# Start-up of the first normalisation: first token block of x loaded in two column halves, first gain row broadcast across partitions through the tensor engine

A Trainium2 kernel in raw Bass, reviewed for correctness before it was run.

## The reference

~~~python
import jax, jax.numpy as jnp
from jax import lax
import numpy as np
D_MODEL = 1024
BATCH = 1
SEQ = 256
DEPTH = 2
N_DENSE = (DEPTH + 1) // 2
N_MOE = DEPTH // 2
MLA_HEADS = 8
MLA_NOPE = 64
MLA_ROPE = 32
MLA_QK = MLA_NOPE + MLA_ROPE
MLA_V = 64
MLA_Q_RANK = D_MODEL // 4
MLA_KV_RANK = D_MODEL // 4
ROPE_BASE = 10000.0
Q_BLOCK = 128
GLA_HEADS = 4
GLA_DK = 64
GLA_DV = 128
GLA_GATE_RANK = 16
GLA_TAU = 16.0
GLA_CHUNK = 16
POOL_WINDOWS = (2, 4, 8, 16)
POOL_GROUP = 128
POOL_WIDTH = 4 * POOL_GROUP
N_BRANCH = 3
BRANCH_WIDTH = 512
D_FF = 2816
N_EXPERTS = 8
TOP_K = 2
D_EXPERT = 1408
EPS = 1e-6
IN_SPLITS = (MLA_Q_RANK, MLA_KV_RANK, MLA_ROPE,
             GLA_HEADS * GLA_DK, GLA_HEADS * GLA_DK, GLA_HEADS * GLA_DV, GLA_GATE_RANK, GLA_HEADS * GLA_DV,
             POOL_WIDTH, N_BRANCH * D_MODEL)
D_IN = sum(IN_SPLITS)
kernel_name = 'hybrid_mla_gla_pool_gated_moe'
def rms_norm(x, g):
    xf = x.astype(jnp.float32)
    y = xf * lax.rsqrt(jnp.mean(xf * xf, axis=-1, keepdims=True) + EPS)
    return (y * g.astype(jnp.float32)).astype(x.dtype)
def rope(x, positions):
    half = x.shape[-1] // 2
    inv_freq = ROPE_BASE ** (-jnp.arange(half, dtype=jnp.float32) / half)
    ang = positions.astype(jnp.float32)[..., None] * inv_freq
    cos = jnp.cos(ang)[:, :, None, :]
    sin = jnp.sin(ang)[:, :, None, :]
    xf = x.astype(jnp.float32)
    x1, x2 = xf[..., :half], xf[..., half:]
    return jnp.concatenate([x1 * cos - x2 * sin, x2 * cos + x1 * sin], axis=-1).astype(x.dtype)
def causal_block_attention(q, k, v):
    B, S, H, Dq = q.shape
    nb = S // Q_BLOCK
    scale = Dq ** -0.5
    key_pos = jnp.arange(S)
    q_blocks = q.reshape(B, nb, Q_BLOCK, H, Dq).transpose(1, 0, 2, 3, 4)
    def one_block(args):
        i, qb = args
        s = jnp.einsum('bqhd,bkhd->bhqk', qb, k, preferred_element_type=jnp.float32) * scale
        q_pos = i * Q_BLOCK + jnp.arange(Q_BLOCK)
        s = jnp.where(key_pos[None, :] <= q_pos[:, None], s, -jnp.inf)
        p = jax.nn.softmax(s, axis=-1).astype(v.dtype)
        return jnp.einsum('bhqk,bkhv->bqhv', p, v)
    o = lax.map(one_block, (jnp.arange(nb), q_blocks))
    return o.transpose(1, 0, 2, 3, 4).reshape(B, S, H, v.shape[-1])
def mla_branch(c_q, c_kv, k_rope, positions, g_cq, w_uq, g_ckv, w_ukv, g_qk_q, g_qk_k):
    B, S, _ = c_q.shape
    q = (rms_norm(c_q, g_cq) @ w_uq).reshape(B, S, MLA_HEADS, MLA_QK)
    kv = (rms_norm(c_kv, g_ckv) @ w_ukv).reshape(B, S, MLA_HEADS, MLA_NOPE + MLA_V)
    k_nope, v = kv[..., :MLA_NOPE], kv[..., MLA_NOPE:]
    k_r = jnp.broadcast_to(k_rope[:, :, None, :], (B, S, MLA_HEADS, MLA_ROPE))
    k = jnp.concatenate([k_nope, k_r], axis=-1)
    q = rms_norm(q, g_qk_q)
    k = rms_norm(k, g_qk_k)
    q = jnp.concatenate([q[..., :MLA_NOPE], rope(q[..., MLA_NOPE:], positions)], axis=-1)
    k = jnp.concatenate([k[..., :MLA_NOPE], rope(k[..., MLA_NOPE:], positions)], axis=-1)
    o = causal_block_attention(q, k, v)
    return o.reshape(B, S, MLA_HEADS * MLA_V)
def gla_branch(q, k, v, gate_lr, out_gate, w_gate_up, b_gate, g_out):
    B, S, _ = q.shape
    N, C, H = S // GLA_CHUNK, GLA_CHUNK, GLA_HEADS
    f32 = jnp.float32
    log_a = jax.nn.log_sigmoid((gate_lr @ w_gate_up + b_gate).astype(f32)) / GLA_TAU
    qc = q.astype(f32).reshape(B, N, C, H, GLA_DK) * (GLA_DK ** -0.5)
    kc = k.astype(f32).reshape(B, N, C, H, GLA_DK)
    vc = v.astype(f32).reshape(B, N, C, H, GLA_DV)
    bc = jnp.cumsum(log_a.reshape(B, N, C, H, GLA_DK), axis=2)
    causal = jnp.tril(jnp.ones((C, C), dtype=bool))[None, None, :, :, None, None]
    diff = bc[:, :, :, None] - bc[:, :, None, :]
    decay = jnp.exp(jnp.where(causal, diff, -jnp.inf))
    attn = jnp.einsum('bnijhd,bnjhd->bnhij', qc[:, :, :, None] * decay, kc)
    o_intra = jnp.einsum('bnhij,bnjhv->bnihv', attn, vc)
    b_last = bc[:, :, -1]
    q_dec = qc * jnp.exp(bc)
    k_dec = kc * jnp.exp(b_last[:, :, None] - bc)
    a_last = jnp.exp(b_last)
    def step(state, xs):
        qd, kd, vv, al = xs
        o = jnp.einsum('bihd,bhdv->bihv', qd, state)
        state = al[..., None] * state + jnp.einsum('bjhd,bjhv->bhdv', kd, vv)
        return state, o
    xs = (jnp.moveaxis(q_dec, 1, 0), jnp.moveaxis(k_dec, 1, 0), jnp.moveaxis(vc, 1, 0), jnp.moveaxis(a_last, 1, 0))
    state0 = jnp.zeros((B, H, GLA_DK, GLA_DV), f32)
    _, o_inter = lax.scan(step, state0, xs)
    o = o_intra + jnp.moveaxis(o_inter, 0, 1)
    o = rms_norm(o.reshape(B, S, H, GLA_DV), g_out).astype(q.dtype)
    o = o * jax.nn.silu(out_gate.reshape(B, S, H, GLA_DV))
    return o.reshape(B, S, H * GLA_DV)
def pool_branch(u, w_pool, pool_scale):
    B, S, _ = u.shape
    uf = u.astype(jnp.float32).reshape(B, S, len(POOL_WINDOWS), POOL_GROUP)
    cs = jnp.cumsum(uf, axis=1)
    t1 = jnp.arange(1, S + 1, dtype=jnp.float32)
    outs = []
    for gi, w in enumerate(POOL_WINDOWS):
        c = cs[:, :, gi]
        c_shift = jnp.pad(c, ((0, 0), (w, 0), (0, 0)))[:, :S]
        mean = (c - c_shift) / jnp.minimum(t1, w)[None, :, None]
        outs.append(mean - uf[:, :, gi])
    pooled = jnp.stack(outs, axis=2).astype(u.dtype)
    y = jnp.einsum('bsgc,gcd->bsgd', pooled, w_pool).reshape(B, S, POOL_WIDTH)
    return y * pool_scale
def swiglu(h, w_gate, w_up, w_down):
    return (jax.nn.silu(h @ w_gate) * (h @ w_up)) @ w_down
def moe_ffn(h, w_router, w_e_gate, w_e_up, w_e_down):
    logits = jnp.einsum('bsd,de->bse', h, w_router, preferred_element_type=jnp.float32)
    top_vals, top_idx = lax.top_k(logits, TOP_K)
    top_w = jax.nn.softmax(top_vals, axis=-1)
    combine = jnp.sum(jax.nn.one_hot(top_idx, N_EXPERTS, dtype=jnp.float32) * top_w[..., None], axis=-2)
    combine = combine.astype(h.dtype)
    y = jnp.zeros_like(h)
    for e in range(N_EXPERTS):
        y = y + combine[..., e:e + 1] * swiglu(h, w_e_gate[e], w_e_up[e], w_e_down[e])
    return y
def setup_inputs(seed: int = 0) -> dict:
    key = jax.random.key(seed)
    ks = jax.random.split(key, 32)
    f32 = jnp.float32
    def w(k, shape, fan_in):
        return jax.random.normal(k, shape, f32) * fan_in ** -0.5
    def gain(k, shape):
        return 1.0 + 0.05 * jax.random.normal(k, shape, f32)
    x = jax.random.normal(ks[0], (BATCH, SEQ, D_MODEL), f32)
    offset = jax.random.randint(ks[1], (BATCH, 1), 0, 1024, dtype=jnp.int32)
    positions = jnp.arange(SEQ, dtype=jnp.int32)[None, :] + offset
    return {
        'x': x,
        'positions': positions,
        'g_mix': gain(ks[2], (DEPTH, D_MODEL)),
        'w_in': w(ks[3], (DEPTH, D_MODEL, D_IN), D_MODEL),
        'g_cq': gain(ks[4], (DEPTH, MLA_Q_RANK)),
        'w_uq': w(ks[5], (DEPTH, MLA_Q_RANK, MLA_HEADS * MLA_QK), MLA_Q_RANK),
        'g_ckv': gain(ks[6], (DEPTH, MLA_KV_RANK)),
        'w_ukv': w(ks[7], (DEPTH, MLA_KV_RANK, MLA_HEADS * (MLA_NOPE + MLA_V)), MLA_KV_RANK),
        'g_qk_q': gain(ks[8], (DEPTH, MLA_QK)),
        'g_qk_k': gain(ks[9], (DEPTH, MLA_QK)),
        'w_gla_gate_up': w(ks[10], (DEPTH, GLA_GATE_RANK, GLA_HEADS * GLA_DK), GLA_GATE_RANK),
        'b_gla_gate': 0.1 * jax.random.normal(ks[11], (DEPTH, GLA_HEADS * GLA_DK), f32),
        'g_gla_out': gain(ks[12], (DEPTH, GLA_DV)),
        'w_pool': w(ks[13], (DEPTH, len(POOL_WINDOWS), POOL_GROUP, POOL_GROUP), POOL_GROUP),
        'pool_scale': gain(ks[14], (DEPTH, POOL_WIDTH)),
        'w_branch': w(ks[15], (DEPTH, N_BRANCH, BRANCH_WIDTH, D_MODEL), BRANCH_WIDTH),
        'w_out': w(ks[16], (DEPTH, D_MODEL, D_MODEL), D_MODEL),
        'g_ffn': gain(ks[17], (DEPTH, D_MODEL)),
        'w_ffn_gate': w(ks[18], (N_DENSE, D_MODEL, D_FF), D_MODEL),
        'w_ffn_up': w(ks[19], (N_DENSE, D_MODEL, D_FF), D_MODEL),
        'w_ffn_down': w(ks[20], (N_DENSE, D_FF, D_MODEL), D_FF),
        'w_router': w(ks[21], (N_MOE, D_MODEL, N_EXPERTS), D_MODEL),
        'w_exp_gate': w(ks[22], (N_MOE, N_EXPERTS, D_MODEL, D_EXPERT), D_MODEL),
        'w_exp_up': w(ks[23], (N_MOE, N_EXPERTS, D_MODEL, D_EXPERT), D_MODEL),
        'w_exp_down': w(ks[24], (N_MOE, N_EXPERTS, D_EXPERT, D_MODEL), D_EXPERT),
    }
def reference(x, positions, g_mix, w_in, g_cq, w_uq, g_ckv, w_ukv, g_qk_q, g_qk_k, w_gla_gate_up, b_gla_gate,
              g_gla_out, w_pool, pool_scale, w_branch, w_out, g_ffn, w_ffn_gate, w_ffn_up, w_ffn_down,
              w_router, w_exp_gate, w_exp_up, w_exp_down):
    B, S, _ = x.shape
    split_points = np.cumsum(IN_SPLITS)[:-1].tolist()
    for layer in range(DEPTH):
        h = rms_norm(x, g_mix[layer])
        proj = h @ w_in[layer]
        (c_q, c_kv, k_rope, gla_q, gla_k, gla_v, gla_lr, gla_og, u_pool, gate_logits) = jnp.split(proj, split_points, axis=-1)
        y_a = mla_branch(c_q, c_kv, k_rope, positions, g_cq[layer], w_uq[layer], g_ckv[layer], w_ukv[layer],
                         g_qk_q[layer], g_qk_k[layer])
        y_b = gla_branch(gla_q, gla_k, gla_v, gla_lr, gla_og, w_gla_gate_up[layer], b_gla_gate[layer], g_gla_out[layer])
        y_c = pool_branch(u_pool, w_pool[layer], pool_scale[layer])
        ys = jnp.stack([y_a, y_b, y_c], axis=2)
        y_d = jnp.einsum('bsnc,ncd->bsnd', ys, w_branch[layer])
        gates = jax.nn.sigmoid(gate_logits.astype(jnp.float32).reshape(B, S, N_BRANCH, D_MODEL)).astype(x.dtype)
        merged = jnp.sum(gates * y_d, axis=2)
        x = x + merged @ w_out[layer]
        h = rms_norm(x, g_ffn[layer])
        i = layer // 2
        if layer % 2 == 0:
            x = x + swiglu(h, w_ffn_gate[i], w_ffn_up[i], w_ffn_down[i])
        else:
            x = x + moe_ffn(h, w_router[i], w_exp_gate[i], w_exp_up[i], w_exp_down[i])
    return x
_drawn_inputs = setup_inputs
def setup_inputs(seed=0):
    import zlib
    import numpy as np
    out = dict(_drawn_inputs(seed))
    spreads = {}
    factors = {'g_cq': 3.548, 'g_ckv': 2.795, 'g_qk_q': 4.46, 'g_qk_k': 4.525}
    for name, (base, spread) in spreads.items():
        noise = np.random.default_rng([zlib.crc32(name.encode()), seed]).standard_normal(out[name].shape)
        drawn = base * np.exp(spread * noise) if base else spread * noise
        out[name] = __import__('jax').numpy.asarray(drawn.astype(out[name].dtype))
    for name, factor in factors.items():
        out[name] = (out[name] * factor).astype(out[name].dtype)
    return out
~~~

## The kernel before

This version passed the check below.

Parts that the change does not touch are left out, as marked.

~~~python
import concourse.bass as bass
from concourse import mybir
from contextlib import ExitStack
import numpy as np
D, T, DEPTH, P = 1024, 256, 2, 128
KD = D // P
TT = T // P
H, NOPE, ROPE, DV = 8, 64, 32, 64
QK = NOPE + ROPE
HALF = ROPE // 2
RANK = D // 4
KR = RANK // P
GH, GDK, GDV, GRANK, GC = 4, 64, 128, 16, 16
TAU = 16.0
LEVELS = 8
WINDOWS = (2, 4, 8, 16)
NG = len(WINDOWS)
NBR, BW = 3, 512
KB = BW // P
DFF, NE, DE = 2816, 8, 1408
EPS = 1e-6
ROPE_BASE = 10000.0
BIG = 1024.0
NEG = -1e30
C_Q, C_KV, C_KR = 0, RANK, 2 * RANK
C_GQ = C_KR + ROPE
C_GK = C_GQ + GH * GDK
C_GV = C_GK + GH * GDK
C_LR = C_GV + GH * GDV
C_OG = C_LR + GRANK
C_U = C_OG + GH * GDV
C_G = C_U + NG * P
UF = DE
FT = UF // P
GROUPS = [(0, 3), (3, 3), (6, 3), (9, 2)]
UNIT_LOADS = ["G0", "U0", "G1", "U1", "D0", "G2", "U2", "D1", "G3", "U3", "D2", "D3"]
NDENSE = DFF // UF
CAP = 96
PASSES = -(-T // CAP)
HALVES = 2 * len(UNIT_LOADS)
NSPLIT, ESPLIT = 3, 4
HALF_OF = {f"{c}{g}": 2 * UNIT_LOADS.index(f"{c}{g}") for c in "GUD" for g in range(len(GROUPS))}
DENSE_AFTER = {HALF_OF[f"U{g}"] + 1: [("gu", g)] for g in range(4)}
EXPERT_AFTER = {3: [("gu", 0), ("scatter", 0)], 4: [("scatter", 1)], 6: [("tr", 0)], 7: [("gu", 1)], 11: [("tr", 1)], 13: [("gu", 2)],
                17: [("tr", 2)], 19: [("gu", 3)], 20: [("tr", 3)]}
BATCHES = [(0, 2), (2, 3), (5, 3)]
BATCH_IN = {1: 1, 3: 2}
BATCH_AFTER = {j: k for k, j in enumerate((7, 8, 9, 10, 13, 14, 15, 16))}
TSLOTS = 5
LOGIT_BANKS = (6, 7)
EARLY, EARLY_PAIRS = 4, 3
LEAD_ZEROS = (3, 3, 2)
DB = 4
COLUMN_ORDER = (0, 2, 1, 3)
# ... lines 55 to 85 left out
AUX, AUX_USES = place_aux()
# ... lines 87 to 89 left out
SLOT, NSLOT = 3072, 4
GB = P * max(n for _, n in GROUPS)
MB = 256
PIECES = 4
PARAMS = [("g_mix", DEPTH * KD), ("g_ffn", DEPTH * KD), ("g_cq", DEPTH * KR), ("g_ckv", DEPTH * KR),
          ("b_gla_gate", DEPTH * 2), ("g_gla_out", DEPTH), ("pool_scale", DEPTH * NG),
          ("g_qk_q", DEPTH), ("g_qk_k", DEPTH)]
PCOL, NPAR = {}, 0
# ... lines 98 to 100 left out
LOADS = (["va", "vb", "cq", "ckv", "gq", "gk", "uq", "oga", "ukv", "ogb", "ua", "ub"]
         + [f"g{i}" for i in range(5)] + ["pool"] + [f"g{i}" for i in range(5, 12)]
         + ["br00", "br01", "br20", "br21", "br10", "br11"] + ["out0", "out2", "out1", "out3"])
NL = len(LOADS)
LAST_USE = {"uq": "q11", "ukv": "kv11", "pool": "pl1"}
W_IN = {"va": (C_GV, 256), "vb": (C_GV + 256, 272), "cq": (C_Q, 256), "ckv": (C_KV, 288), "gq": (C_GQ, 256), "gk": (C_GK, 256),
        "oga": (C_OG, 256), "ogb": (C_OG + 256, 256), "ua": (C_U, 256), "ub": (C_U + 256, 256)}
GATE_LOADS = [f"g{i}" for i in range(12)]
BRANCH_LOADS = [f"br{n}{hf}" for n in (0, 2, 1) for hf in range(2)]
OUT_LOADS = [f"out{m}" for m in (0, 2, 1, 3)]
SPLIT = list(W_IN) + GATE_LOADS + BRANCH_LOADS + OUT_LOADS
SPLIT_NO = {name: i for i, name in enumerate(SPLIT)}
READER = {**{x: x for x in W_IN}, "ckv": "ckv1", "vb": "lr", **{x: f"b{x[2]}{x[3]}1" for x in BRANCH_LOADS},
          "out2": "w01", "out3": "w11"}
PIECE_WORDS = {x: KD // PIECES * W_IN[x][1] if x in W_IN else 512 for x in SPLIT}
OPEN = [f"g{i}" for i in range(0, 12, 2)] + ["out0", "out1"]
USED = [PIECES if x in OPEN else PIECES - 1 for x in SPLIT]
FIRST_ZEROS, MORE_ZEROS = 13, 5
# ... lines 119 to 122 left out
NB = 6
QUADS = [f"{a}{hf}" for a in range(TT) for hf in range(2)]
MIX_USES = (["hm00", "hm01", "va", "hm10", "hm11", "vb", "lr", "cq", "ckv0", "ckv1", "gq", "lt0", "lt1", "gk"]
# ... lines 126 to 134 left out
USES = [(L, u) for L in range(DEPTH) for u in MIX_USES]
# ... lines 136 to 145 left out
USE, MIX_END = place_uses()
def hybrid_trunk(nc, A, out):
    F32, F32R, I32, U32, BF16 = (mybir.dt.float32, mybir.dt.float32r, mybir.dt.int32, mybir.dt.uint32,
                                 mybir.dt.bfloat16)
    ALU, ACT, AX = mybir.AluOpType, mybir.ActivationFunctionType, mybir.AxisListType
    ADD, SUB, MUL, MAX, MIN = ALU.add, ALU.subtract, ALU.mult, ALU.max, ALU.min
    ctx = ExitStack()
    with ctx:
        def sb(name, shape, dt=F32):
            return ctx.enter_context(nc.sbuf_tensor(name, shape, dt))
        def over(*wanted):
            with ExitStack() as tmp:
                return [tmp.enter_context(nc.sbuf_tensor(name, shape, dt)) for name, shape, dt in wanted]
        sems = {}
        def sem(name):
            if name not in sems:
                sems[name] = ctx.enter_context(nc.semaphore(name))
            return sems[name]
        ring = sb("ring", [P, NSLOT, SLOT])
        x_tok = sb("x_tok", [P, TT, D])
        hT, = over(("hT", [P, KD, T], F32))
        hTe, w_hi_last = over(("hTe", [P, TSLOTS, 2, KD, CAP], F32R), ("w_hi_last", [P, 1, SLOT // 2], F32R))
# ... lines 168 to 182 left out
        sqs = [big[:, 5120:5120 + H * QK], big[:, 0:H * QK]]
        xn = big[:, 0:TT * D].rearrange("p (a d) -> p a d", a=TT)
        gain = big[:, TT * D:TT * D + D]
        squares = big[:, TT * D + D:TT * D + 2 * D]
        w_hi, w_lo, w_lo_last = over(("w_hi", [P, NSPLIT, SLOT // 2], F32R), ("w_lo", [P, NSPLIT, SLOT // 2], F32R),
# ... lines 188 to 195 left out
        PT = sb("PT", [P, 2, 3 * P])
# ... lines 197 to 200 left out
        PADW = max(WINDOWS)
# ... lines 202 to 228 left out
        ident = sb("ident", [P, P])
        ones = sb("ones", [P, P])
        zb = sb("zb", [P, P], BF16)
        maskc = sb("maskc", [P, 3 * P])
# ... lines 233 to 256 left out
        def by_row(ap, n):
            return ap.unsqueeze(2).broadcast_to([P, TT, n])
        def every(ap, n):
            return ap.unsqueeze(1).broadcast_to([ap.shape[0], n, T])
        rdiag = u[:, 0, PADW:PADW + T]
        mx = small[:, 16:20].rearrange("p (a b) -> p a b", a=2)
# ... lines 263 to 284 left out
        PS = ctx.enter_context(nc.psum_tensor("PS", [P, 8, 512], F32))
# ... lines 286 to 348 left out
        PER = len(UNIT_LOADS) // NSLOT
# ... lines 350 to 353 left out
            if x < 0:
                return
            before, y = divmod(x, len(SPLIT))
            last = SPLIT[y]
            if p < PIECES - 1 or last in OPEN:
                eng.wait_ge(sem("piece_used"), sum(USED) * before + sum(USED[:y]) + p + 1)
            elif last in GATE_LOADS:
                eng.wait_ge(sem("gate_full1"), gate_no(before, int(last[1:])) + 1)
            else:
                _, full, _, n = use(before, READER[last])
                eng.wait_ge(full, n + 1)
        def piece_no(L, name, p):
            return PIECES * (len(SPLIT) * L + SPLIT_NO[name]) + p
        def piece_of(L, name, p):
            n = PIECE_WORDS[name]
            s, _ = slot_of(L, name)
            return ring[:, s, p * n:(p + 1) * n], m_hi[:, p, 0:n], m_lo[:, p, 0:n]
        block = ctx.enter_context(nc.Block())
        @block.sync
        def _(sp):
            x_rows = A["x"].rearrange("b (a p) d -> p (b a) d", p=P)
            sp.dma_start(x_tok[:, 0, :], x_rows[:, 0, :]).then_inc(sem("x_in0"), 16)
            w_in, w_uq, w_ukv = A["w_in"], A["w_uq"], A["w_ukv"]
            def kp(ap):
                return ap.rearrange("(k p) c -> p k c", p=P)
            def mixer_read(L, name):
                if name in SPLIT:
                    sp.wait_ge(sem("m_lo_ready"), piece_no(L, name, PIECES - 1) + 1)
                    return
                _, full, _, n = use(L, LAST_USE[name])
                sp.wait_ge(full, n + 1)
            def unit_read(u, i):
                wait_lo(sp, u, 2 * i + 1)
            def mixer_load(L, name):
                s, _ = slot_of(L, name)
                i = LOADS.index(name)
                if i == NSLOT - 1 and L == 0:
                    sp.wait_ge(use(-1, "par")[1], 1)
                if i >= NSLOT:
                    mixer_read(L, LOADS[i - NSLOT])
                elif L > 0:
                    unit_read(dense_unit(NDENSE - 1), len(UNIT_LOADS) - NSLOT + i)
                def put(src, cols, first=0):
                    kk = src.shape[0] // P
                    dst = ring[:, s, first:first + kk * cols].rearrange("p (k c) -> p k c", k=kk)
                    sp.dma_start(dst, kp(src)).then_inc(sem(f"slot_full{s}"), 16)
                if name == "va" and L == 0:
                    c0, cn = W_IN[name]
                    half = KD // 2 * cn
                    sp.dma_start(ring[:, s, 0:half].rearrange("p (k c) -> p k c", k=KD // 2), kp(w_in[L, 0:D // 2, c0:c0 + cn]))\
                      .then_inc(sem("va_first"), 16)
                    put(w_in[L, D // 2:D, c0:c0 + cn], cn, half)
# ... lines 406 to 412 left out
                elif name == "pool":
                    dst = ring[:, s, 0:NG * P].rearrange("p (g c) -> p g c", g=NG)
                    sp.dma_start(dst, A["w_pool"][L].rearrange("g p c -> p g c")).then_inc(sem(f"slot_full{s}"), 16)
                elif name[:2] == "br":
                    n, hf = int(name[2]), int(name[3])
# ... lines 418 to 424 left out
            def unit_loads(kind, wg, wu, wd, x, uo):
                wg, wu, wd = wg[x], wu[x], wd[x]
                for i, name in enumerate(UNIT_LOADS):
# ... lines 428 to 438 left out
                    else:
                        w = wg if name[0] == "G" else wu
                        src = w[:, g0 * P:(g0 + gn) * P].rearrange("(k p) c -> p k c", p=P)
                        dst = ring[:, s, 0:KD * gn * P].rearrange("p (k c) -> p k c", k=KD)
                    sp.dma_start(dst, src).then_inc(sem(f"slot_full{s}"), 16)
            for i, name in enumerate(LOADS):
                mixer_load(0, name)
                if i == 0:
                    sp.dma_start(x_tok[:, 1, :], x_rows[:, 1, :]).then_inc(sem("x_in1"), 16)
                if i == 2:
                    for a in range(TT):
                        sp.dma_start(posi[:, a:a + 1], A["positions"][:, a * P:(a + 1) * P].rearrange("b p -> p b"))\
                          .then_inc(sem("pos_in"), 16)
                    for x, g in enumerate(("g_qk_q", "g_qk_k")):
                        for L in range(DEPTH):
                            sp.dma_start(grope[:, x, L, :], A[g][L:L + 1, NOPE:QK].broadcast_to([P, ROPE]))\
                              .then_inc(sem("grope_in"), 16)
            fg = A["w_ffn_gate"][0].rearrange("k (u c) -> u k c", c=UF)
            fu = A["w_ffn_up"][0].rearrange("k (u c) -> u k c", c=UF)
            fd = A["w_ffn_down"][0].rearrange("(u k) c -> u k c", k=UF)
            unit_loads(0, fg, fu, fd, 0, 0)
            with sp.Fori(1, NDENSE) as i:
                unit_loads(0, fg, fu, fd, i, i)
            for name in LOADS:
                mixer_load(1, name)
            eg, eu, ed = A["w_exp_gate"][0], A["w_exp_up"][0], A["w_exp_down"][0]
            unit_loads(1, eg, eu, ed, 0, 0)
            with sp.Fori(1, NE) as e:
                unit_loads(1, eg, eu, ed, e, e)
            y = out.rearrange("b (a p) d -> p (b a) d", p=P)
            def store(passes):
                for i, c in enumerate(COLUMN_ORDER):
                    a, d = divmod(c, 2)
                    sp.wait_ge(sem("sum_done"), i + 1 if isinstance(passes, int) else 4 * passes)
                    sp.dma_start(y[:, a, d * 512:(d + 1) * 512], x_tok[:, a, d * 512:(d + 1) * 512]).then_inc(sem("stored"), 16)
            sp.wait_ge(sem("passes_known"), 1)
            npass = sp.value_load(npi[0:1, 0:1], min_val=1, max_val=PASSES)
            store(1)
            with sp.If(npass > 1):
                with sp.Fori(1, npass) as r:
                    with sp.Fori(0, NE) as e:
                        unit_loads(1, eg, eu, ed, e, r * NE + e)
                store(npass)
                sp.wait_ge(sem("stored"), 128)
            sp.wait_ge(sem("stored"), 64)
        @block.tensor
        def _(pe):
# ... lines 486 to 499 left out
            def turn_h(L, which, a, c):
                w = 2 * L + (which == "hf")
                bank, full = begin(L, f"{which}{a}{c}")
                if w == 2 * DEPTH - 1:
                    evacuated(L, f"w{c}{a}")
                    rows = x_tok
                else:
                    pe.wait_ge(sem("xn_ready"), norm_block(w, a, c) + 1)
                    rows = xn
                for i in range(4):
                    mm = pe.transpose(bank[:, i * P:(i + 1) * P], rows[:, a, (4 * c + i) * P:(4 * c + i + 1) * P], ident[:, :])
                mm.then_inc(full, 1)
            def spread(w):
                if w == 1:
                    pe.wait_ge(sem("gate_free0"), gate_no(1, 0))
                pe.wait_ge(sem("diag_ready"), w + 1)
                pe.matmul(PS[:, 6, 0:T], ones[:, :], rdiag, start=True, stop=True).then_inc(sem("rnb_full"), 1)
            def used_piece(mm, L, name, p, full=None):
                if p < PIECES - 1 or name in OPEN:
# ... lines 519 to 562 left out
                            for y, (xx, ww) in enumerate(((x_hi, hi), (x_lo, hi), (x_hi, lo))):
                                mm = pe.matmul(dsts[a], xx[:, kt, t], ww[:, k, :],
                                               start=(kt == 0 and y == 0 and (a == 0 or fulls[0] is not None)),
                                               stop=(kt == total - 1 and y == 2), skip_group_check=True)
                        if a == TT - 1:
                            used_piece(mm, L, name, p, fulls[a])
                    if a == 0 and fulls[0] is not None:
                        mm.then_inc(fulls[0], 1)
            def pair(L, name):
                bank, full = begin(L, name)
                by_pieces(L, name, [(full, [(bank[:, j * T:(j + 1) * T], j * P, P, None) for j in range(2)])])
            def by_tokens(L, name):
                bank, full = begin(L, name)
                return (full, [(bank[:, a * 256:(a + 1) * 256], 0, 256, a) for a in range(TT)])
            def zeros(n, b):
                for _ in range(n):
                    pe.matmul(PS[:, b, :], zb[:, :], zb[:, :].unsqueeze(1).broadcast_to([P, 4, P]), start=True, stop=True,
                              skip_group_check=True)
            IDLE_BANK = USE[(-1, "par")][0]
            pe.wait_ge(sem("zeros_ready"), 1)
            zeros(FIRST_ZEROS, IDLE_BANK)
            pe.wait_ge(sem("ident_ready"), 1)
            def parameters():
                pe.wait_ge(sem("params_in"), 16 * len(PARAMS))
                bank, full = begin(-1, "par")
                pe.transpose(bank[:, 0:NPAR], ring[0:NPAR, NSLOT - 1, 0:P], ident[0:NPAR, 0:NPAR]).then_inc(full, 1)
            def mixer(L):
                if L == 0:
                    turn_h(L, "hm", 0, 0), turn_h(L, "hm", 0, 1)
                    zeros(MORE_ZEROS, IDLE_BANK)
                bank, full = begin(L, "va")
                token_after_token(L, "va", [bank[:, a * 256:(a + 1) * 256] for a in range(TT)], [None, full],
                                  between={(0, 2 if L else 3): [lambda: turn_h(L, "hm", 1, 0)], (1, 0): [lambda: turn_h(L, "hm", 1, 1)]}, source="hm")
                if L == 0:
                    parameters()
                vb = by_tokens(L, "vb")
                bank, full = begin(L, "lr")
                by_pieces(L, "vb", [vb, (full, [(bank[0:GRANK, 0:T], 256, GRANK, None)])])
                spread(2 * L)
                by_pieces(L, "cq", [by_tokens(L, "cq")])
                groups = []
                for a in range(TT):
                    bank, full = begin(L, f"ckv{a}")
# ... lines 606 to 823 left out
            def dense(u, first=False):
# ... lines 825 to 837 left out
                for j in range(HALVES):
# ... lines 839 to 845 left out
                    if name[0] == "D":
                        if first and name == "D0" and j % 2 == 0:
# ... lines 848 to 852 left out
                            for b in range(4, 8):
                                pe.matmul(PS[:, b, :], zb[:, :], zb[:, :].unsqueeze(1).broadcast_to([P, 4, P]), start=True,
                                          stop=True, skip_group_check=True)
                        if j % 2 == 0:
# ... lines 857 to 909 left out
            LAST_BANK = LOGIT_BANKS[1]
            pe.wait_ge(sem("tri_ready"), 1)
            pe.wait_ge(sem("msel_ready"), 1)
            pe.matmul(rank_of[1], ones[:, :], msel[:, 0, :], start=True, stop=False, skip_group_check=True)
            pe.matmul(rank_of[0], tri, msel[:, 0, :], start=False, stop=True, skip_group_check=True).then_inc(sem("rank_full"), 1)
            zeros(LEAD_ZEROS[0], idle_bank)
# ... lines 916 to 970 left out
            def row_scales(r):
# ... lines 972 to 978 left out
                if isinstance(r, int):
                    for a in range(TT):
                        mm = pe.matmul(totals, ones[:, :], msel[:, a, :], start=(a == 0), stop=(a == TT - 1))
                    mm.then_inc(sem("totals_full"), 1)
            def last_scatter(r, n, i):
# ... lines 984 to 1093 left out
        def _(pool):
            step = Chain(pool, sem("pool_step"))
            pool.memset(zb[:], 0.0).then_inc(sem("zeros_ready"), 1)
            pool.memset(ring[:, NSLOT - 1, 0:P], 0.0).then_inc(sem("rows_clear"), 1)
            for t, v in ((ident, 0.0), (ones, 1.0), (eps, EPS)):
                pool.memset(t[:], v).then_inc(sem("pool_step"), 1)
                step.n += 1
# ... lines 1101 to 1116 left out
            for v in range(1, LEVELS - 1):
# ... lines 1118 to 1122 left out
                step(pool.tensor_copy(lower[:, v - 1, :].rearrange("p (n m) -> p n m", m=64),
                                      x.unsqueeze(1).broadcast_to([P, 4, 64])))
            pool.iota(cnt[:, :], pattern=[[1, PADW]], base=1, channel_multiplier=0).then_inc(sem("iotas"), 1)
            pool.iota(sloti[:, :], pattern=[[1, CAP]], base=0, channel_multiplier=0).then_inc(sem("iotas"), 1)
            for L in range(DEPTH):
# ... lines 1128 to 1147 left out
                W = PADW + T
                step(pool.tensor_tensor(pwa[:, :, 1:W], u[:, :, 1:W], u[:, :, 0:W - 1], ADD))
                step(pool.tensor_tensor(pwb[:, 1:, 3:W], pwa[:, 1:, 3:W], pwa[:, 1:, 1:W - 2], ADD))
                step(pool.tensor_tensor(pwa[:, 2:, 7:W], pwb[:, 2:, 7:W], pwb[:, 2:, 3:W - 4], ADD))
                step(pool.tensor_tensor(pwb[:, 3, 15:W], pwa[:, 3, 15:W], pwa[:, 3, 7:W - 8], ADD))
                for g, w in enumerate(WINDOWS):
                    win = (pwa if g % 2 == 0 else pwb)[:, g, :]
                    step(pool.tensor_tensor(win[:, PADW:2 * PADW], win[:, PADW:2 * PADW], winf[:, g, :], MUL))
                    step(pool.tensor_scalar(win[:, PADW:W], win[:, PADW:W], 1.0 / w, None, MUL))
                    pool.tensor_tensor(u[:, g, PADW:W], win[:, PADW:W], u[:, g, PADW:W], SUB).then_inc(sem("pooled"), 1)
                _, f, _, n = use(L, "pt7")
                pool.wait_ge(f, n + 1)
                pool.memset(attn[:, :, :], 0.0).then_inc(sem("attn_clear"), 1)
                for v in range(3, LEVELS + 1):
                    decayed(v)
            _, f, _, n = use(DEPTH - 1, "pl1")
            pool.wait_ge(f, n + 1)
            step(pool.memset(tri, 1.0))
            pool.affine_select(out=tri, in_=tri, compare_op=ALU.is_ge, fill=0.0, base=-1, pattern=[[1, P]],
                               channel_multiplier=-1).then_inc(sem("tri_ready"), 1)
        @block.scalar
        def _(act):
            rows = ring[:, NSLOT - 1, 0:P]
            act.dma_start(gain, A["g_mix"][0:1, :].broadcast_to([P, D])).then_inc(sem("gain_in"), 16)
            act.wait_ge(sem("rows_clear"), 1)
            for name, n in PARAMS:
                r0 = PCOL[name]
                wide = QK if name in ("g_qk_q", "g_qk_k") else P
                src = A[name] if wide == QK else A[name].rearrange("l (k p) -> (l k) p", p=P)
                act.dma_start(rows[r0:r0 + n, 0:wide], src).then_inc(sem("params_in"), 16)
            act.dma_start(wgu[:, :, :], A["w_gla_gate_up"].rearrange("l r c -> r l c")).then_inc(sem("gu_in"), 16)
            act.dma_start(wr[:, :, :], A["w_router"][0].rearrange("(k p) e -> p k e", p=P)).then_inc(sem("router_in"), 16)
            def full(L, name):
                bank, f, free, n = use(L, name)
                act.wait_ge(f, n + 1)
                return bank, free
            def freed(L, name):
                _, _, free, n = use(L, name)
                act.wait_ge(free, n + 1)
            def pcol(name, i=0, rows=P):
                return par[0:rows, PCOL[name] + i:PCOL[name] + i + 1]
            def two(ap):
                return ap.rearrange("p (a t) -> p a t", a=2)
            def split(L, name, pieces=range(PIECES)):
                s, r = slot_of(L, name)
                if (L, name) == (0, "va") and max(pieces) < PIECES // 2:
                    act.wait_ge(sem("va_first"), 16)
                else:
                    act.wait_ge(sem(f"slot_full{s}"), 16 * r)
                for p in pieces:
                    piece_done(act, L, name, p)
                    raw, hi, _ = piece_of(L, name, p)
                    act.activation(hi, raw, ACT.Copy).then_inc(sem("m_hi_ready"), 1)
            FIRST, LAST = range(PIECES - 1), [PIECES - 1]
            def load_gain(w):
                act.dma_start(gain, A[("g_mix", "g_ffn")[w % 2]][w // 2:w // 2 + 1, :].broadcast_to([P, D])).then_inc(sem("gain_in"), 16)
            def squared(w, a):
                if w == 0:
                    act.wait_ge(sem(f"x_in{a}"), 16)
                if a:
                    act.wait_ge(sem("squared"), 2 * w + 1)
                act.activation(squares, x_tok[:, a, :], ACT.Square, accum_out=ssn[:, a:a + 1]).then_inc(sem("squared"), 1)
            def roots(w):
                act.wait_ge(sem("squared"), 2 * w + 2)
                act.activation(inv_rms(w), ssn[:, :], ACT.Sqrt, bias=eps[:, 0:1], scale=1.0 / D).then_inc(sem("rn_ready"), 1)
            def high(w, a, c):
                bank, free = full(w // 2, f"{('hm', 'hf')[w % 2]}{a}{c}")
                x = bank.rearrange("p (k t) -> p k t", t=P)
                k = slice(4 * c, 4 * c + 4)
                if w == 2 * DEPTH - 1:
                    act.activation(hT[:, k, a * P:(a + 1) * P], x, ACT.Copy).then_inc(free, 1)
                else:
                    act.activation(h_hi[:, k, a * P:(a + 1) * P], x, ACT.Copy).then_inc(sem("h_hi_ready"), 1)
            def token_high(a, c):
                d = slice(c * 512, (c + 1) * 512)
                act.wait_ge(sem("xn_ready"), norm_block(2 * DEPTH - 1, a, c) + 1)
                act.activation(htok_hi[:, a, d], xn[:, a, d], ACT.Copy).then_inc(sem("htok_hi_ready"), 1)
            def spread(w):
                act.wait_ge(sem("rnb_full"), w + 1)
                act.activation(rnb[:, :], PS[:, 6, 0:T], ACT.Copy).then_inc(sem("rnb_set"), 1)
            def mixer(L):
# ... lines 1229 to 1236 left out
                if L == 0:
# ... lines 1238 to 1240 left out
                    c = PCOL["g_qk_q"]
                    act.activation(par[NOPE:QK, c:c + 2 * DEPTH], ones[NOPE:QK, 0:2 * DEPTH], ACT.Copy).then_inc(sem("gains_ready"), 1)
                squared(w, 0), squared(w, 1), roots(w)
                split(L, "cq", FIRST)
# ... lines 1245 to 1541 left out
        def _(dve):
# ... lines 1543 to 1554 left out
            def tables():
                TWO_PI = 2 * np.pi
# ... lines 1557 to 1563 left out
                step(dve.tensor_copy(posf, posi))
                step(dve.tensor_tensor(ang[:, 0, :].rearrange("p (a j) -> p a j", a=TT), posf.unsqueeze(2).broadcast_to([P, TT, HALF]),
                                       invf[:, :].unsqueeze(1).broadcast_to([P, TT, HALF]), MUL))
                for j, shift in ((1, 0.25), (2, 0.0)):
                    step(dve.tensor_scalar(angk, ang[:, 0, :], 1 / TWO_PI, shift, MUL, ADD))
# ... lines 1569 to 1585 left out
            def rope_factors():
# ... lines 1587 to 1589 left out
                for L in range(DEPTH):
                    for x in range(2):
                        g = grope[:, x, L, :].rearrange("p (s j) -> p s j", s=2)
                        by_cos, by_sin = (ropes[:, L, x, i, :, :].rearrange("p a (s j) -> p a s j", s=2) for i in range(2))
                        for s in range(2):
                            gs, other = (g[:, i, :].unsqueeze(1).broadcast_to([P, TT, HALF]) for i in (s, 1 - s))
                            dve.tensor_tensor(by_cos[:, :, s, :], cos, gs, MUL)
                            ins = dve.scalar_tensor_tensor(by_sin[:, :, s, :], sin, 1.0 if s else -1.0, other, MUL, MUL)
                step(ins)
            def latent_inverse(L):
                dve.wait_ge(sem("latent_roots"), L + 1)
                step(dve.reciprocal(rl[:, :], rl[:, :]))
                two_rl = rl.rearrange("p (g a) -> p g a", g=2)
                dve.tensor_tensor(two_rl, two_rl, inv_rms(2 * L).unsqueeze(1).broadcast_to([P, 2, TT]), MUL)\
                   .then_inc(sem("latent_inverse"), 1)
                dve.wait_ge(sem("latent_inverse"), L + 1)
                bank, free = full(L, "cq")
                for a in range(TT):
                    ins = dve.tensor_scalar(latn[:, a, 0:RANK], bank[:, a * RANK:(a + 1) * RANK], rl[:, a:a + 1], None, MUL)
                ins.then_inc(free, 1)
            def turn_rope(x, tmp, by_cos, by_sin, last):
                for s in range(2):
                    ins = dve.tensor_tensor(tmp[..., s * HALF:(s + 1) * HALF], x[..., (1 - s) * HALF:(2 - s) * HALF],
                                            by_sin[..., s * HALF:(s + 1) * HALF], MUL)
                step(ins)
                step(dve.tensor_tensor(x, x, by_cos, MUL))
                last(dve.tensor_tensor(x, x, tmp, ADD))
            def gained(w, a, c):
                d = slice(c * 512, (c + 1) * 512)
                dve.wait_ge(sem("gain_in"), 16 * (w + 1))
                if w == 0:
                    dve.wait_ge(sem(f"x_in{a}"), 16)
                dve.tensor_tensor(xn[:, a, d], x_tok[:, a, d], gain[:, d], MUL).then_inc(sem("xn_ready"), 1)
            def low(w, a, c):
                bank, free = full(w // 2, f"{('hm', 'hf')[w % 2]}{a}{c}")
                y = (slice(None), slice(4 * c, 4 * c + 4), slice(a * P, (a + 1) * P))
                dve.wait_ge(sem("h_hi_ready"), norm_block(w, a, c) + 1)
                dve.tensor_tensor(h_lo[y], bank.rearrange("p (k t) -> p k t", t=P), h_hi[y].bitcast(F32), SUB).then_inc(free, 1)
            def token_low(a, c):
                d = slice(c * 512, (c + 1) * 512)
                dve.wait_ge(sem("htok_hi_ready"), norm_block(0, 0, 0) + a + 2 * c + 1)
                dve.tensor_tensor(htok_lo[:, a, d], xn[:, a, d], htok_hi[:, a, d].bitcast(F32), SUB).then_inc(sem("htok_lo_ready"), 1)
            def inverse(w):
                dve.wait_ge(sem("rn_ready"), w + 1)
                ins = dve.reciprocal(inv_rms(w), inv_rms(w))
                if w % 2 == 0:
                    step(ins)
                    x = 4 * DEPTH + w
                    ins = dve.tensor_scalar(rns[:, x:x + 2], inv_rms(w), 0.5, None, MUL)
                ins.then_inc(sem("rn_set"), 1)
                dve.wait_ge(sem("rn_set"), w + 1)
            def diagonal(w):
                if w == 0:
                    dve.wait_ge(sem("inv_freq"), HALF)
# ... lines 1644 to 1651 left out
            FIRST, LAST = range(PIECES - 1), [PIECES - 1]
            def mixer(L):
# ... lines 1654 to 1659 left out
                def x_dense(a, c):
                    x = x_tok[:, a, c * 512:(c + 1) * 512]
                    dve.scalar_tensor_tensor(x, PS[:, 4 + 2 * a + c, :], inv_rms(w - 1, a), x, MUL, ADD).then_inc(sem("x_dense"), 1)
                    dve.wait_ge(sem("x_dense"), 2 * a + c + 1)
# ... lines 1664 to 1719 left out
                turn_rope(krt[:, 0, :, :], krt[:, 1, :, :], by_cos, by_sin, step)
                by_cos, by_sin = (ropes[:, L, 0, i, :, :].unsqueeze(2).broadcast_to([P, TT, H, ROPE]) for i in range(2))
                turn_rope(qt[:, :, :, NOPE:QK], qtmp, by_cos, by_sin, lambda ins: ins.then_inc(sem("q_turned"), 1))
                for a in range(TT):
# ... lines 1724 to 1726 left out
                dve.tensor_tensor(rk16.rearrange("p (a h) -> p a h", a=TT), rk16.rearrange("p (a h) -> p a h", a=TT),
                                  sskr.unsqueeze(2).broadcast_to([P, TT, H]), ADD).then_inc(sem("k_sums"), 1)
                split(L, "ua", FIRST)
                dve.wait_ge(sem("qk_roots"), L + 1)
# ... lines 1731 to 1733 left out
                for x in QUADS:
                    a, hf = int(x[0]), int(x[1])
                    bank, free = full(L, f"kv{x}")
                    rk = rk16[:, a * H + 4 * hf:a * H + 4 * hf + 4].unsqueeze(2).broadcast_to([P, 4, NOPE])
                    dve.tensor_tensor(kt_[:, a, 4 * hf:4 * hf + 4, 0:NOPE],
                                      bank.rearrange("p (h c) -> p h c", h=4)[:, :, 0:NOPE], rk, MUL).then_inc(free, 1)
                for a in range(TT):
                    rk = rk16[:, a * H:(a + 1) * H].unsqueeze(2).broadcast_to([P, H, ROPE])
                    ins = dve.tensor_tensor(kt_[:, a, :, NOPE:QK], krt[:, 0, a, :].unsqueeze(1).broadcast_to([P, H, ROPE]), rk, MUL)
                ins.then_inc(sem("k_scaled"), 1)
                out_gate(1)
# ... lines 1745 to 1755 left out
                def longer(v):
                    dve.wait_ge(sem("upper_exp"), level(L, v))
                    x = halves(cum[:, :, :].rearrange("p d t -> p (d t)"), v)
                    ends = x[:, :, 0, -1:].broadcast_to([P, T >> (v - 1), 1 << (v - 1)])
                    dve.tensor_tensor(x[:, :, 1, :], x[:, :, 1, :], ends, ADD).then_inc(sem("cum_ready"), 1)
                    dve.wait_ge(sem("cum_ready"), level(L, v + 1))
                def to_end(v):
                    if v > 2:
                        dve.wait_ge(sem("qkd_ready"), level(L, v - 2))
                    x = halves(cum[:, :, :].rearrange("p d t -> p (d t)"), v)
                    ends = x[:, :, 0, -1:].broadcast_to([P, T >> (v - 1), 1 << (v - 1)])
                    dve.tensor_tensor(halves(wexp[:, v % 2, :], v)[:, :, 0, :], ends, x[:, :, 0, :], SUB)\
                       .then_inc(sem("to_end"), 1)
# ... lines 1769 to 1773 left out
                if L == 0:
                    dve.wait_ge(sem("gains_ready"), 1)
                    dve.wait_ge(sem("router_in"), 16)
                    c = PCOL["g_ffn"] + (DEPTH - 1) * KD
                    dve.tensor_tensor(wr[:, :, :], wr[:, :, :], par[:, c:c + KD].unsqueeze(2).broadcast_to([P, KD, NE]), MUL)\
                       .then_inc(sem("router_ready"), 1)
                for x in QUADS:
# ... lines 1781 to 1811 left out
                def near(v):
                    if v == 0:
                        dve.wait_ge(sem("attn_clear"), L + 1)
                    for c in range(2):
# ... lines 1816 to 1818 left out
                        if v == 0:
                            ins = dve.copy_predicated(attn[:, c, :].rearrange("p (n t) -> p n t", t=P),
                                                      ident[:, :].bitcast(I32).unsqueeze(1).broadcast_to([P, 4, P]),
                                                      bank.rearrange("p (n t) -> p n t", t=P))
                        elif v < LEVELS - 1:
# ... lines 1824 to 1925 left out
                def x_plus(c, a):
                    bank, free = full(L, f"w{c}{a}")
                    x = x_tok[:, a, c * 512:(c + 1) * 512]
                    dve.scalar_tensor_tensor(x, bank, 0.5, x, MUL, ADD).then_inc(free, 1)
                    freed(L, f"w{c}{a}")
# ... lines 1931 to 2000 left out
            def chosen(a):
# ... lines 2002 to 2005 left out
                step(dve.tensor_copy(rf8[:, a, 0:2], ri8[:, a, 0:2]))
                step(dve.tensor_tensor(m12[:, a, :, :], iot8[:, :].unsqueeze(1).broadcast_to([P, 2, NE]),
                                       rf8[:, a, 0:2].unsqueeze(2).broadcast_to([P, 2, NE]), ALU.is_equal))
                dve.tensor_tensor(msel[:, a, :], m12[:, a, 0, :], m12[:, a, 1, :], ADD).then_inc(sem("msel_ready"), 1)
                dve.wait_ge(sem("msel_ready"), a + 1)
# ... lines 2011 to 2014 left out
            def selected(a, e0, ne):
                dve.tensor_tensor(psel[:, a, e0:e0 + ne], slots[:, :].unsqueeze(1).broadcast_to([P, ne, CAP]),
                                  pos[:, a, e0:e0 + ne].unsqueeze(2).broadcast_to([P, ne, CAP]), ALU.is_equal)\
                   .then_inc(sem("psel_ready"), 1)
            mixer(0)
# ... lines 2020 to 2043 left out
            def added(r, e, part):
                for c in (2 * part, 2 * part + 1):
                    b, uses = aux_use(r, "scatter", e, c)
                    wait_aux_full(dve, b, uses)
                    a, d = divmod(c, 2)
                    x = x_tok[:, a, d * 512:(d + 1) * 512]
                    dve.scalar_tensor_tensor(x, PS[:, 4 + b, :], wt[:, a, e - 1:e], x, MUL, ADD).then_inc(sem(f"aux_free{b}"), 1)
            def expert(r, e, n):
# ... lines 2052 to 2091 left out
            def weigh():
# ... lines 2093 to 2096 left out
                pairs = rsm[:, 4:8].rearrange("p (j a) -> p j a", j=2)
                step(dve.tensor_tensor(pairs, pairs, inv_rms(2 * DEPTH - 1).unsqueeze(1).broadcast_to([P, 2, TT]), MUL))
                for a in range(TT):
                    step(dve.tensor_scalar(wt[:, a, :], m12[:, a, 1, :], rsm[:, 6 + a:7 + a], None, MUL))
# ... lines 2101 to 2156 left out
_INS = ["x", "positions", "g_mix", "w_in", "g_cq", "w_uq", "g_ckv", "w_ukv", "g_qk_q", "g_qk_k", "w_gla_gate_up",
        "b_gla_gate", "g_gla_out", "w_pool", "pool_scale", "w_branch", "w_out", "g_ffn", "w_ffn_gate", "w_ffn_up",
        "w_ffn_down", "w_router", "w_exp_gate", "w_exp_up", "w_exp_down"]
def kernel(**inputs):
# ... lines 2161 to 2166 left out
    for name in _INS:
        a = _np.ascontiguousarray(inputs[name])
        arrays[f"in_{name}_dram"] = a
        aps[name] = nc.dram_tensor(f"in_{name}_dram", a.shape, _mybir.dt.from_np(a.dtype), kind="ExternalInput").ap()
    out = nc.dram_tensor("out_dram", (1, T, D), _mybir.dt.float32, kind="ExternalOutput").ap()
# ... lines 2172 to 2175 left out
~~~

## The change

The change shortens the path to the first transposes. The first token block of `x` arrives in two column halves, so the first gain multiply can begin when half of it has landed. The first `g_mix` row is fetched as a single 4 KiB row instead of a 128-partition broadcast, and a K=1 matmul with `ones` spreads it over the partitions into PSUM banks 6 and 7. The vector engine then takes the layer-0 gain from PSUM, while later gain loads stay as they were.

~~~diff
--- before.py
+++ after.py
@@ -371,9 +371,10 @@
         block = ctx.enter_context(nc.Block())
         @block.sync
         def _(sp):
             x_rows = A["x"].rearrange("b (a p) d -> p (b a) d", p=P)
-            sp.dma_start(x_tok[:, 0, :], x_rows[:, 0, :]).then_inc(sem("x_in0"), 16)
+            for c in range(2):
+                sp.dma_start(x_tok[:, 0, c * 512:(c + 1) * 512], x_rows[:, 0, c * 512:(c + 1) * 512]).then_inc(sem("x_in0"), 16)
             w_in, w_uq, w_ukv = A["w_in"], A["w_uq"], A["w_ukv"]
             def kp(ap):
                 return ap.rearrange("(k p) c -> p k c", p=P)
             def mixer_read(L, name):
@@ -580,8 +581,12 @@
                               skip_group_check=True)
             IDLE_BANK = USE[(-1, "par")][0]
             pe.wait_ge(sem("zeros_ready"), 1)
             zeros(FIRST_ZEROS, IDLE_BANK)
+            pe.wait_ge(sem("gain_in"), 16)
+            for c in range(2):
+                mm = pe.matmul(PS[:, 6 + c, :], ones[0:1, :], gain[0:1, c * 512:(c + 1) * 512], start=True, stop=True)
+            mm.then_inc(sem("first_gain"), 1)
             pe.wait_ge(sem("ident_ready"), 1)
             def parameters():
                 pe.wait_ge(sem("params_in"), 16 * len(PARAMS))
                 bank, full = begin(-1, "par")
@@ -1167,9 +1172,9 @@
                                channel_multiplier=-1).then_inc(sem("tri_ready"), 1)
         @block.scalar
         def _(act):
             rows = ring[:, NSLOT - 1, 0:P]
-            act.dma_start(gain, A["g_mix"][0:1, :].broadcast_to([P, D])).then_inc(sem("gain_in"), 16)
+            act.dma_start(gain[0:1, :], A["g_mix"][0:1, :]).then_inc(sem("gain_in"), 16)
             act.wait_ge(sem("rows_clear"), 1)
             for name, n in PARAMS:
                 r0 = PCOL[name]
                 wide = QK if name in ("g_qk_q", "g_qk_k") else P
@@ -1202,9 +1207,9 @@
             def load_gain(w):
                 act.dma_start(gain, A[("g_mix", "g_ffn")[w % 2]][w // 2:w // 2 + 1, :].broadcast_to([P, D])).then_inc(sem("gain_in"), 16)
             def squared(w, a):
                 if w == 0:
-                    act.wait_ge(sem(f"x_in{a}"), 16)
+                    act.wait_ge(sem(f"x_in{a}"), 16 if a else 32)
                 if a:
                     act.wait_ge(sem("squared"), 2 * w + 1)
                 act.activation(squares, x_tok[:, a, :], ACT.Square, accum_out=ssn[:, a:a + 1]).then_inc(sem("squared"), 1)
             def roots(w):
@@ -1617,10 +1622,11 @@
             def gained(w, a, c):
                 d = slice(c * 512, (c + 1) * 512)
                 dve.wait_ge(sem("gain_in"), 16 * (w + 1))
                 if w == 0:
-                    dve.wait_ge(sem(f"x_in{a}"), 16)
-                dve.tensor_tensor(xn[:, a, d], x_tok[:, a, d], gain[:, d], MUL).then_inc(sem("xn_ready"), 1)
+                    dve.wait_ge(sem("first_gain"), 1)
+                    dve.wait_ge(sem(f"x_in{a}"), 16 if a else 16 * (c + 1))
+                dve.tensor_tensor(xn[:, a, d], x_tok[:, a, d], gain[:, d] if w else PS[:, 6 + c, :], MUL).then_inc(sem("xn_ready"), 1)
             def low(w, a, c):
                 bank, free = full(w // 2, f"{('hm', 'hf')[w % 2]}{a}{c}")
                 y = (slice(None), slice(4 * c, 4 * c + 4), slice(a * P, (a + 1) * P))
                 dve.wait_ge(sem("h_hi_ready"), norm_block(w, a, c) + 1)
~~~

## The check

The check is the build for the chip, then a run in the instruction-level simulator with its race detector on. The run must end, and the outputs must be finite and agree with the reference within bounds. The ways it can end:

A. it passes
B. a data race: two accesses to the same memory (SBUF, PSUM or DRAM) that nothing orders, a PSUM bank conflict among them
C. a semaphore race: a wait that different increments can meet, or an increment or clear that is not ordered with a wait and can change what the wait sees
D. deadlock or hang: instructions wait on each other for ever, whether the build finds the cycle, the simulator stops, or the run times out
E. NaN or inf turns up in an output or on the way
F. wrong values: finite, but they differ from the reference by more than the check allows
G. a read of memory that was never written or still holds another tile's data, or an access out of bounds
H. the build refuses the kernel: no space, an operand or instruction that the hardware rules do not allow, or a check of the builder such as low-precision accumulation
I. the chip stops the program with an error

## The review, before the run

**The `ones` operand of the new matmuls (least trusted).** The tensor engine now reads `ones[0:1, :]` directly after `zeros(FIRST_ZEROS, IDLE_BANK)`.

- The waits passed by then are `zeros_ready` >= 1 and `gain_in` >= 16. The `pe.wait_ge(sem("ident_ready"), 1)` line comes after the new matmuls.
- `ones` is written on GpSimd by the loop `for t, v in ((ident, 0.0), (ones, 1.0), (eps, EPS))`. That loop runs after the `zb` memset that raises `zeros_ready`, and after the `ring` memset that raises `rows_clear`. The memset of `ones` raises only `pool_step`, which the tensor engine does not wait on here.
- `gain_in` gives no indirect order. The scalar queue issues the gain DMA before its own `act.wait_ge(sem("rows_clear"), 1)`, so it depends on nothing from GpSimd.
- No chain of semaphores therefore leads from the memset to the read. Thirteen cold 512-column matmuls take about 5.5 µs, so the memset will normally have finished and the values will be right. That is timing, not order, and a race detector should report it.
- The older use in `spread` reads `ones` only after `diag_ready`, and it comes after the `ident_ready` wait in program order.

**`x_in0`.** Two DMAs each add 16 to one semaphore, with no wait between them.

- The vector engine waits for `16 * (c + 1)`. For c = 0 that is 16 while both transfers may be in flight.
- The Trainium skill's DMA page says the sixteen increments come from separate engines, and that two DMAs in flight on one semaphore can fill an intermediate count before the first has landed. So 16 does not identify the first half, and `x_tok[:, 0, 0:512]` could be read early.
- The code avoids this elsewhere: `va_first` is separate from `slot_full`, and `x_in1` from `x_in0`. `pos_in` and `params_in` collect several DMAs; the `params_in` wait is for the full total.
- The scalar engine's wait of 32 in `squared` is the full total and is sound.
- This is a second real fault. On the vector engine, though, the `x_in0` wait follows `dve.wait_ge(sem("first_gain"), 1)`, so the `ones` read happens before it.

**Banks 6 and 7.** `first_gain` is raised by the second matmul, and matmuls complete in order, so both banks are full before any `gained(0, ...)`.
- The mixer's rotating banks are 0 to 5 (`NB = 6`), and `zeros` uses `IDLE_BANK` among them.
- The next writer of bank 6 shown is `spread(0)`. It comes after `turn_h(0, "hm", 1, 1)` in tensor order, which waits for the fourth `xn_ready`. By then all four reads of banks 6 and 7 are done. Safe.

**`gain`.** Only row 0 is written for w = 0, and only row 0 is read, by the matmuls. `gain[:, d]` is read only when `w` is nonzero, after a full broadcast load. The matmul read precedes `first_gain`, which precedes `xn_ready`, so a reload that waits for the old gain's consumers also covers the tensor engine. The counts `16 * (w + 1)` still hold.

**Counts and deadlock.** `first_gain` is raised once and waited for at 1. The gain DMA is issued at the head of the scalar queue and needs nothing from the tensor engine. There is no cycle.

**Operand rules and numerics.** The matmul has K = 1, M = 128 and N = 512 in fp32, one bank each, with `start` and `stop` set. The vector operation has one SBUF and one PSUM input, which is allowed. Multiplying by 1.0 with a single term should leave the gain unchanged within tolerance. The two DMA halves cover all 1024 columns of token block 0.

Chances: A 4%, B 60%, C 31%, D 1%, E 1%, F 1%, G 1%, H 1%, I 0%.

Forecast: B.

## The result

The version failed with a data race.

~~~text
RaceCondition: Single-core race (core 0)
READ(ones) without proper synchronization with prior op WRITE(ones) which is Pool instruction #8, but this READ is only synchronized with Pool instructions through #5.
Prior Instruction I-11759 :  PL Memset out=[dt.float32@ones_set:[[128, 128], [1, 128]]] mode=Const constant=1065353216  update:S[pool_step]++1
Current Instruction I-518 :  PE Matmult wait:S[gain_in]>=16 out=[dt.float32@PS_set+3072:[[4096, 128], [1, 512]]] in=[dt.float32@big_set+2048:[[6144, 1], [1, 512]], dt.float32@ones_set:[[128, 1], [1, 128]]] start_tensor_calc=True stop_tensor_calc=True tile_size=(32, 128) tile_position=(0, 0) 
~~~

## The repair

A later version passed the same check. Against the failing version:

~~~diff
--- before.py
+++ after.py
@@ -367,19 +367,20 @@
         def piece_of(L, name, p):
             n = PIECE_WORDS[name]
             s, _ = slot_of(L, name)
             return ring[:, s, p * n:(p + 1) * n], m_hi[:, p, 0:n], m_lo[:, p, 0:n]
         block = ctx.enter_context(nc.Block())
         @block.sync
         def _(sp):
             x_rows = A["x"].rearrange("b (a p) d -> p (b a) d", p=P)
             for c in range(2):
-                sp.dma_start(x_tok[:, 0, c * 512:(c + 1) * 512], x_rows[:, 0, c * 512:(c + 1) * 512]).then_inc(sem("x_in0"), 16)
+                sp.dma_start(x_tok[:, 0, c * 512:(c + 1) * 512], x_rows[:, 0, c * 512:(c + 1) * 512])\
+                  .then_inc(sem(("x_in0", "x_in0b")[c]), 16)
             w_in, w_uq, w_ukv = A["w_in"], A["w_uq"], A["w_ukv"]
             def kp(ap):
                 return ap.rearrange("(k p) c -> p k c", p=P)
             def mixer_read(L, name):
                 if name in SPLIT:
                     sp.wait_ge(sem("m_lo_ready"), piece_no(L, name, PIECES - 1) + 1)
                     return
                 _, full, _, n = use(L, LAST_USE[name])
                 sp.wait_ge(full, n + 1)
@@ -576,23 +577,23 @@
                 bank, full = begin(L, name)
                 return (full, [(bank[:, a * 256:(a + 1) * 256], 0, 256, a) for a in range(TT)])
             def zeros(n, b):
                 for _ in range(n):
                     pe.matmul(PS[:, b, :], zb[:, :], zb[:, :].unsqueeze(1).broadcast_to([P, 4, P]), start=True, stop=True,
                               skip_group_check=True)
             IDLE_BANK = USE[(-1, "par")][0]
             pe.wait_ge(sem("zeros_ready"), 1)
             zeros(FIRST_ZEROS, IDLE_BANK)
+            pe.wait_ge(sem("ident_ready"), 1)
             pe.wait_ge(sem("gain_in"), 16)
             for c in range(2):
                 mm = pe.matmul(PS[:, 6 + c, :], ones[0:1, :], gain[0:1, c * 512:(c + 1) * 512], start=True, stop=True)
             mm.then_inc(sem("first_gain"), 1)
-            pe.wait_ge(sem("ident_ready"), 1)
             def parameters():
                 pe.wait_ge(sem("params_in"), 16 * len(PARAMS))
                 bank, full = begin(-1, "par")
                 pe.transpose(bank[:, 0:NPAR], ring[0:NPAR, NSLOT - 1, 0:P], ident[0:NPAR, 0:NPAR]).then_inc(full, 1)
             def mixer(L):
                 if L == 0:
                     turn_h(L, "hm", 0, 0), turn_h(L, "hm", 0, 1)
                     zeros(MORE_ZEROS, IDLE_BANK)
                 bank, full = begin(L, "va")
@@ -1202,19 +1203,21 @@
                 for p in pieces:
                     piece_done(act, L, name, p)
                     raw, hi, _ = piece_of(L, name, p)
                     act.activation(hi, raw, ACT.Copy).then_inc(sem("m_hi_ready"), 1)
             FIRST, LAST = range(PIECES - 1), [PIECES - 1]
             def load_gain(w):
                 act.dma_start(gain, A[("g_mix", "g_ffn")[w % 2]][w // 2:w // 2 + 1, :].broadcast_to([P, D])).then_inc(sem("gain_in"), 16)
             def squared(w, a):
                 if w == 0:
-                    act.wait_ge(sem(f"x_in{a}"), 16 if a else 32)
+                    act.wait_ge(sem(f"x_in{a}"), 16)
+                    if a == 0:
+                        act.wait_ge(sem("x_in0b"), 16)
                 if a:
                     act.wait_ge(sem("squared"), 2 * w + 1)
                 act.activation(squares, x_tok[:, a, :], ACT.Square, accum_out=ssn[:, a:a + 1]).then_inc(sem("squared"), 1)
             def roots(w):
                 act.wait_ge(sem("squared"), 2 * w + 2)
                 act.activation(inv_rms(w), ssn[:, :], ACT.Sqrt, bias=eps[:, 0:1], scale=1.0 / D).then_inc(sem("rn_ready"), 1)
             def high(w, a, c):
                 bank, free = full(w // 2, f"{('hm', 'hf')[w % 2]}{a}{c}")
                 x = bank.rearrange("p (k t) -> p k t", t=P)
@@ -1618,19 +1621,19 @@
                                             by_sin[..., s * HALF:(s + 1) * HALF], MUL)
                 step(ins)
                 step(dve.tensor_tensor(x, x, by_cos, MUL))
                 last(dve.tensor_tensor(x, x, tmp, ADD))
             def gained(w, a, c):
                 d = slice(c * 512, (c + 1) * 512)
                 dve.wait_ge(sem("gain_in"), 16 * (w + 1))
                 if w == 0:
                     dve.wait_ge(sem("first_gain"), 1)
-                    dve.wait_ge(sem(f"x_in{a}"), 16 if a else 16 * (c + 1))
+                    dve.wait_ge(sem("x_in0b" if (a, c) == (0, 1) else f"x_in{a}"), 16)
                 dve.tensor_tensor(xn[:, a, d], x_tok[:, a, d], gain[:, d] if w else PS[:, 6 + c, :], MUL).then_inc(sem("xn_ready"), 1)
             def low(w, a, c):
                 bank, free = full(w // 2, f"{('hm', 'hf')[w % 2]}{a}{c}")
                 y = (slice(None), slice(4 * c, 4 * c + 4), slice(a * P, (a + 1) * P))
                 dve.wait_ge(sem("h_hi_ready"), norm_block(w, a, c) + 1)
                 dve.tensor_tensor(h_lo[y], bank.rearrange("p (k t) -> p k t", t=P), h_hi[y].bitcast(F32), SUB).then_inc(free, 1)
             def token_low(a, c):
                 d = slice(c * 512, (c + 1) * 512)
                 dve.wait_ge(sem("htok_hi_ready"), norm_block(0, 0, 0) + a + 2 * c + 1)
~~~

## Which parts matter

Each of these was run through the same check:

- the repair without its part at lines 589 to 589 (from `pe.wait_ge(sem("ident_ready"), 1)`) of the failing version: passed the check
- only the part of the repair at lines 585 to 585 (from `pe.wait_ge(sem("gain_in"), 16)`) of the failing version: failed with a semaphore race ("SemaphoreRace: DVE (I-15564) waits for semaphore $100 x_in0 >= 16, which can be met by SP (I-52) (incremented it to 16) and also by SP (I-53) (incremented it to 32): on hardware the wait may pass after either.")
- the repair without its part at lines 376 to 376 (from `sp.dma_start(x_tok[:, 0, c * 512:(c + 1) * 512], x_rows[:, 0, c * 512:`) of the failing version: failed with a semaphore race ("SemaphoreRace: DVE (I-15564) waits for semaphore $100 x_in0 >= 16, which can be met by SP (I-52) (incremented it to 16) and also by SP (I-53) (incremented it to 32): on hardware the wait may pass after either.")
- the repair without its part at lines 1211 to 1211 (from `act.wait_ge(sem(f"x_in{a}"), 16 if a else 32)`) of the failing version: deadlocked ("DeadlockException: Deadlock detected! / simulate(): machine quiescent with 13 timeline(s) still parked — deadlock: /   core 0 I-11837: parked on SemWait { wait: SyncWait { sync_type: semaphore, id: 110, ant_name: Some("bank_free5"), wait_mode: sem_ge_imm, wait_value: Some(2), wait_reg: None }, receive_overhead_ns: 8 }")
- the repair without its part at lines 1627 to 1627 (from `dve.wait_ge(sem(f"x_in{a}"), 16 if a else 16 * (c + 1))`) of the failing version: deadlocked ("DeadlockException: Deadlock detected! / simulate(): machine quiescent with 30 timeline(s) still parked — deadlock: /   core 0 I-11837: parked on SemWait { wait: SyncWait { sync_type: semaphore, id: 110, ant_name: Some("bank_free5"), wait_mode: sem_ge_imm, wait_value: Some(2), wait_reg: None }, receive_overhead_ns: 8 }")
- only the part of the repair at lines 376 to 376 (from `sp.dma_start(x_tok[:, 0, c * 512:(c + 1) * 512], x_rows[:, 0, c * 512:`) of the failing version: failed with a data race, as before

## Why

**Where it goes wrong.** The change puts two matmuls on the tensor engine directly after `zeros(FIRST_ZEROS, IDLE_BANK)`. Their stationary operand is `ones[0:1, :]`. They are guarded by `pe.wait_ge(sem("zeros_ready"), 1)` and `pe.wait_ge(sem("gain_in"), 16)`, and they stand before `pe.wait_ge(sem("ident_ready"), 1)`.

**What those waits cover.**
- `zeros_ready` is raised by GpSimd's memset of `zb`. After it GpSimd issues the memset of `ring[:, NSLOT - 1, 0:P]`, then of `ident`, then of `ones`, so `ones` is three instructions later. That matches the tool's text: the read is ordered "through #5" and the write is "#8".
- The memset of `ones` raises only `pool_step`, on which the tensor engine does not wait here.
- `gain_in` comes from the first DMA on the scalar queue, which is issued before `act.wait_ge(sem("rows_clear"), 1)`. It carries no order from GpSimd.

**Which matmul.** The output is `PS_set+3072`, and 6 * 512 = 3072, the start of bank 6. The moving operand is `big_set+2048`, and `TT * D` = 2048, the first half of `gain`. The tool therefore caught the c = 0 matmul.

**What cures it.** The `ident_ready` wait added at line 585 orders the read after the memset. This is real order and does not merely quiet the checker. With that part alone the data race no longer appears, and the run fails later on `x_in0`. The increment of `ident_ready` is in lines left out, but the detector accepts it as following the write of `ones`. Removing the old wait at line 589 does not matter: the repair without that removal passed.

**A second fault.** Both halves of token block 0 add 16 to `x_in0`, and the vector engine waits for 16 at c = 0. Either DMA could meet that wait, as the run with only line 585 reports. In the failing version this vector wait follows the `first_gain` wait, so the matmul comes first.

The part at line 376 removes this fault by giving the second half its own semaphore, `x_in0b`. Without that part the semaphore race returns.

Lines 1211 and 1627 must change with it, because `x_in0` then reaches only 16:
- Without 1211, `squared(0, 0)` on the scalar engine waits for 32 for ever.
- Without 1627, `gained(0, 0, 1)` on the vector engine waits for 16 * 2 = 32 for ever.

Both runs deadlocked. The instruction printed there is parked on `bank_free5`, and its engine is not named. That these two waits can never be met follows from the arithmetic; how the printed instruction depends on them is not shown.

**Not settled.** No run shows whether `ones` would actually have held a wrong value.

## On a chip

It could do harm: the code has no semaphore order between the GpSimd memset and the tensor read, and the Trainium skill's overview page says engines run in parallel and synchronize only through semaphores. A read before the memset would spread whatever bytes `ones` held in place of 1.0, giving wrong gains. By that skill's TensorE page the 13 leading zero matmuls give roughly 5 µs, so the memset would probably finish first, but no chip run is shown.

## The review in hindsight

The review forecast B, and the read of `ones` that it named is the one the tool reports. The deciding step was to ask what each earlier wait really covers: it noted that "The memset of `ones` raises only `pool_step`", that `gain_in` "depends on nothing from GpSimd", and that `ident_ready` comes later. It did not take the delay of the 13 zero matmuls for order ("That is timing, not order").

It also found the shared `x_in0` count as a separate fault, which the partial run confirmed. It chose between B and C by seeing that the vector engine's `x_in0` wait follows its `first_gain` wait, so the matmul read comes earlier.

Parts of the bank 6 and 7 argument rested on lines not shown: which banks the mixer uses depends on `place_uses`, and that `turn_h(0, "hm", 1, 1)` waits for the fourth `xn_ready` depends on `norm_block`, and both bodies are left out. The later version passed with the same bank 6 and 7 reads, so the check found no fault there.

## What to carry to other kernels

When a new instruction is placed ahead of an existing wait, list every operand it reads and find the semaphore that covers each write, constants set up by another engine included. A wait on an engine's earlier instruction does not cover its later ones, and filler work in front of the read is delay, not order. When one DMA is split into two and the first half is waited on alone, give each half its own semaphore and change every wait on the old total; in this kernel, leaving out either part gave a race or a hang.
